# A change to a kernel

A Trainium2 kernel in raw Bass for eight cores. Each change is traced through the code before it is run; then its result is given, and at the end why.

## The inputs

From the reference program:

~~~python
D_MODEL = 1024
BATCH = 32
SEQ = 2048
DEPTH = 4
DEC_BATCH = 8
DEC_SEQ = 32
PAST_LEN = 2048
CHUNK = 64
N_MIXERS = 2
EXPAND = 2
E_A = EXPAND * D_MODEL
E_B = EXPAND * D_MODEL
CONV_W = 3
POOL_WINDOWS = (2, 4, 8, 16)
N_POOL_GROUPS = len(POOL_WINDOWS)
G_B = E_B // N_POOL_GROUPS
POOL_HIST = max(POOL_WINDOWS) - 1
P_DIM = 256
N_A = (DEPTH + 1) // 2
N_B = DEPTH // 2
EPS = 1e-6
kernel_name = "hybrid_conv_pool_stream_step"
def setup_inputs(seed: int = 0) -> dict:
    key = jax.random.key(seed)
    ks = jax.random.split(key, 20)
    f32 = jnp.float32
    nrm = lambda k, s, sc: jax.random.normal(k, s, f32) * sc
    return {
        "x_prompt": nrm(ks[0], (BATCH, SEQ, D_MODEL), 1.0),
        "x_sample": nrm(ks[1], (DEC_BATCH, DEC_SEQ, D_MODEL), 1.0),
        "state_conv": nrm(ks[2], (N_A, DEC_BATCH, CONV_W - 1, E_A), 1.0),
        "state_pool": nrm(ks[3], (N_B, DEC_BATCH, POOL_HIST, E_B), 1.0),
        "p_prompt": nrm(ks[4], (DEPTH, BATCH, SEQ, P_DIM), 1.0),
        "p_sample": nrm(ks[5], (DEPTH, DEC_BATCH, DEC_SEQ, P_DIM), 1.0),
        "norm_g": 1.0 + nrm(ks[6], (DEPTH, D_MODEL), 0.05),
        "w_in_a": nrm(ks[7], (N_A, D_MODEL, 4 * E_A), D_MODEL ** -0.5),
        "conv_w_a": nrm(ks[8], (N_A, CONV_W, E_A), CONV_W ** -0.5),
        "w_out_a": nrm(ks[9], (N_A, E_A, D_MODEL), 0.5 * E_A ** -0.5),
        "w_in_b": nrm(ks[10], (N_B, D_MODEL, 2 * E_B), D_MODEL ** -0.5),
        "w_grp_b": nrm(ks[11], (N_B, N_POOL_GROUPS, G_B, G_B), G_B ** -0.5),
        "scale_b": 1.0 + nrm(ks[12], (N_B, E_B), 0.1),
        "w_out_b": nrm(ks[13], (N_B, E_B, D_MODEL), 0.5 * E_B ** -0.5),
        "w_pe": nrm(ks[14], (DEPTH, P_DIM, D_MODEL), P_DIM ** -0.5),
        "w_pg": nrm(ks[15], (DEPTH, D_MODEL, D_MODEL), D_MODEL ** -0.5),
        "final_g": 1.0 + nrm(ks[16], (D_MODEL,), 0.05),
    }
~~~

## The kernel

This version passes the check below. Parts that the changes do not touch are left out, as marked.

~~~python
import numpy as np
import concourse.bass as bass
import concourse.mybir as mybir
from concourse.bass_utils import run_bass_kernel_spmd
F32 = mybir.dt.float32
BF16 = mybir.dt.bfloat16
AF = mybir.ActivationFunctionType
ALU = mybir.AluOpType
NCORE = 8
D = 1024
NC_D = 8
E = 2048
NC_E = 16
DEPTH = 4
SEQ = 2048
TP = 1024
TS = 32
# ... lines 18 to 24 stand in the diff
NROW = 8
STAGGER = True
WARM_A = 10
WARM_B = 18
C_G = 0
# ... lines 30 to 35 left out
def weight_blocks():
    src, cac = [], []
    for l in range(DEPTH):
        if l % 2 == 0:
            for j in range(NC_E):
                src.append(("ain", l, j, 4096))
        else:
# ... lines 43 to 54 stand in the diff
    for kind, l, idx, n in blocks:
        off[(kind, l, idx)] = (pos, n)
        pos += n
    return off, pos
SRC, CAC = weight_blocks()
SOFF, WTOT = offsets(SRC)
COFF, CTOT = offsets(CAC)
# ... lines 62 to 66 left out
class Buf:
    __slots__ = ("w", "r")
    def __init__(self):
        self.w = None
        self.r = []
class Gen:
    ENG = ("pe", "act", "dve", "pool", "sp")
    def __init__(self, sem_handles):
        self.free_sems = list(sem_handles)
        self.ops = {e: [] for e in self.ENG}
        self.seen = {e: {} for e in self.ENG}
        self.prog = {e: self.new_sem() for e in ("pe", "act", "dve", "pool")}
        self.dma_sems = []
    def new_sem(self):
        return Sem(self.free_sems.pop(0))
    def new_dma_sem(self):
        s = self.new_sem()
        self.dma_sems.append(s)
        return s
    def _wait(self, e, ev):
        s, v = ev
        own = self.prog.get(e)
        if s is own:
            if e == "pe":
                return
            if v < s.n - 1:
                return
        if self.seen[e].get(s, 0) >= v:
            return
        self.seen[e][s] = v
        self.ops[e].append(("wait", s, v))
    def _deps(self, e, reads, writes):
        for b in reads:
            if b.w is not None:
                self._wait(e, b.w)
        for b in writes:
            if b.w is not None:
                self._wait(e, b.w)
            for ev in b.r:
                self._wait(e, ev)
    @staticmethod
    def _mark(ev, reads, writes):
        s = ev[0]
        for b in reads:
            b.r = [x for x in b.r if x[0] is not s] + [ev]
        for b in writes:
            b.w = ev
            b.r = []
    def emit(self, e, fn, reads=(), writes=(), inc=True):
        self._deps(e, reads, writes)
        s = self.prog[e]
        if inc:
            s.n += 1
            ev = (s, s.n)
            self.ops[e].append(("ins", fn, s, 1))
        else:
            ev = (s, s.n + 1)
            self.ops[e].append(("ins", fn, None, 0))
        self._mark(ev, reads, writes)
    def dma(self, q, out_ap, in_ap, sem, reads=(), writes=()):
        self._deps(q, reads, writes)
        if sem.n > 0:
            self._wait(q, (sem, sem.n))
        sem.n += 16
        ev = (sem, sem.n)
        self.ops[q].append(("ins", (lambda eng: eng.dma_start(out=out_ap, in_=in_ap)), sem, 16))
        self._mark(ev, reads, writes)
    def finish(self, q="sp"):
        for s in self.dma_sems:
            if s.n > 0:
                self._wait(q, (s, s.n))
    def replay(self, e, eng):
        for op in self.ops[e]:
            if op[0] == "wait":
                eng.wait_ge(op[1].h, op[2])
            else:
# ... lines 143 to 150 stand in the diff
        if scale is not None:
            kw["scale"] = scale
        if bias is not None:
            kw["bias"] = bias
        self.emit("act", (lambda a: a.activation(out=out, in_=in_, func=func, **kw)), reads, writes)
    def tt(self, out, in0, in1, op, reads, writes):
        self.emit("dve", (lambda v: v.tensor_tensor(out=out, in0=in0, in1=in1, op=op)), reads, writes)
    def stt(self, out, in0, scalar, in1, op0, op1, reads, writes):
# ... lines 159 to 166 left out
    def memset(self, e, ap, val, writes):
        self.emit(e, (lambda v: v.memset(ap, val)), (), writes)
class Tile:
    def __init__(self, T, x_src, p_src, y_dst, first, last, is_prompt, st_out):
        self.T = T
        self.x_src = x_src
        self.p_src = p_src
        self.y_dst = y_dst
        self.first = first
# ... lines 176 to 178 left out
        self.segs = [(s, min(512, T - s)) for s in range(0, T, 512)]
def build_program():
# ... lines 181 to 189 left out
    wst = dt("wst", [128, WTOT], F32, kind="ExternalInput").ap()
    yp = dt("yp", [NTILE_P, 128, NC_D, 2, 512], F32, kind="ExternalOutput").ap()
    ys = dt("ys", [128, NC_D, TS], F32, kind="ExternalOutput").ap()
    cop = dt("cop", [4, 128, 2, NC_E, 2], F32, kind="ExternalOutput").ap()
    pop = dt("pop", [128, 2, 2, 8 * NLAST], F32, kind="ExternalOutput").ap()
    cos = dt("cos", [128, 2, NC_E, 2], F32, kind="ExternalOutput").ap()
    wcache = dt("wcache", [128, CTOT], BF16, kind="Internal").ap()
    import contextlib
    with contextlib.ExitStack() as es:
        sb = lambda name, shape, dtp: es.enter_context(nc.sbuf_tensor(name, shape, dtp))
# ... lines 200 to 232 stand in the diff
        sq_b = [Buf() for _ in range(4)]
# ... lines 234 to 247 stand in the diff
        s_p = [g.new_dma_sem(), g.new_dma_sem()]
        s_yo = [g.new_dma_sem() for _ in range(NC_D)]
        s_c = g.new_dma_sem()
        s_sti = [g.new_dma_sem(), g.new_dma_sem()]
        s_pst = [g.new_dma_sem(), g.new_dma_sem()]
        s_sto = [g.new_dma_sem(), g.new_dma_sem()]
        s_wb = [g.new_dma_sem() for _ in range(NSLOT)]
        cache_b = {k: Buf() for k in COFF}
# ... lines 256 to 269 stand in the diff
        cxs.rows, cxs.row_b = rows_s, [[Buf(), Buf()] for _ in range(NROW)]
# ... lines 271 to 277 stand in the diff
        def next_bank():
            b = state["bank"]
            while b in state["hold"]:
                b = (b + 1) % 8
            state["bank"] = (b + 1) % 8
            return b
        def take_slot():
            i = state["blk"]
            state["blk"] = i + 1
            return i % NSLOT
        def next_block(kind, l, idx):
            key = (kind, l, idx)
            if state["replay"]:
                k_, s_ = state["log"].pop(0)
                assert k_ == key, (k_, key)
                return s_
# ... lines 294 to 335 stand in the diff
            k = l // 2
            T = tile.T
            rd = tuple(b for c in range(NC_D) for b in tile.cx.xb_b[c])
            o = tile.lastpos * 15
            g.act(hlast[:, k, :, o:o + 15], tile.cx.xb[:, :, T - 15:T], AF.Copy, rd, (hlast_b[k],))
        def pool_states(l):
            k = l // 2
            for gi in range(4):
                s = next_block("bw", l, gi)
                bk = next_bank()
# ... lines 346 to 350 left out
                rb_ = (row_b[gi // 2][0], row_b[gi // 2][1])
                o = (gi % 2) * 4 * NLAST
                g.act(rows[:, gi // 2, o:o + 4 * NLAST], ps[:, bk, 0:4 * NLAST], AF.Copy, (bank_b[bk],), rb_)
                if gi % 2 == 1:
                    g.dma("sp", pop[:, k, gi // 2, :], rows[:, gi // 2, 0:8 * NLAST], s_pst[gi // 2], reads=rb_)
        def cc(idx):
            return cst[:, idx:idx + 1]
        def hs(tile, c, si, n):
            return tile.cx.Hf[tile.hb][:, 2 * c + si, 0:n]
        def hfull(tile, c):
            if tile.T == TP:
                return tile.cx.Hf[tile.hb][:, 2 * c:2 * c + 2, :]
# ... lines 363 to 372 stand in the diff
            return (tile.cx.row_b[6 + tile.hb][0], tile.cx.row_b[6 + tile.hb][1])
# ... lines 374 to 396 stand in the diff
            bks = [next_bank() for _ in tile.segs]
            state["hold"] |= set(bks)
            return {"tile": tile, "banks": bks, "set": sset}
        def sq_idx(ss, c):
            return ss["set"] * 2 + (c % 2)
        def stats_act(ss, c):
            tile = ss["tile"]
# ... lines 404 to 431 stand in the diff
            rows, row_b = tile.cx.rows, tile.cx.row_b
            r4 = (row_b[4][0], row_b[4][1])
            cs, n = tile.segs[si]
            bk = ss["banks"][si]
            g.act(rows[:, 4, cs:cs + n], ps[:, bk, 0:n], AF.Ln, (bank_b[bk], eps_b), r4,
                  scale=1.0 / D, bias=epsb[:, 0:1])
            g.act(rr(tile, cs, n), rows[:, 4, cs:cs + n], AF.Exp, r4, rrB(tile), scale=-0.5)
# ... lines 439 to 447 left out
        def stats_end(ss):
            tile = ss["tile"]
            rows, row_b = tile.cx.rows, tile.cx.row_b
            r4 = (row_b[4][0], row_b[4][1])
            for si, (cs, n) in enumerate(tile.segs):
                bk = ss["banks"][si]
                g.act(rows[:, 4, cs:cs + n], ps[:, bk, 0:n], AF.Ln, (bank_b[bk], eps_b),
                      r4, scale=1.0 / D, bias=epsb[:, 0:1])
            for si, (cs, n) in enumerate(tile.segs):
                g.act(rr(tile, cs, n), rows[:, 4, cs:cs + n], AF.Exp, r4, rrB(tile), scale=-0.5)
            state["hold"] -= set(ss["banks"])
        def norm_apply_seg(tile, l, si):
            xb, xb_b = tile.cx.xb, tile.cx.xb_b
            if si >= len(tile.segs):
                return
# ... lines 463 to 469 stand in the diff
        def norm_apply_jobs(tile, l, si):
            xb, xb_b = tile.cx.xb, tile.cx.xb_b
# ... lines 472 to 485 stand in the diff
                state["side"].pop(0)()
        def flush_side():
            while state["side"]:
                state["side"].pop(0)()
        def mixer_a(tile, l, staggered):
            xb, xb_b = tile.cx.xb, tile.cx.xb_b
            rows, row_b = tile.cx.rows, tile.cx.row_b
            HALF = tile.cx.HALF
            k = l // 2
            T = tile.T
            cp = tile.cpar
# ... lines 497 to 504 left out
            def unit_a(j, si, s, kc_outer, hook=None):
# ... lines 506 to 512 left out
                bks = [next_bank() for _ in range(4)]
# ... lines 514 to 526 left out
                acc = rows[:, 4, ho:ho + n]
                gz = rows[:, 5, ho:ho + n]
                g.act(hh, ps[:, bh, 0:n], AF.Copy, (bank_b[bh],), (row_b[2][hp],))
                g.tt(rows[:, vr, 2 + cs:2 + cs + n], ps[:, bc, 0:n], hh, ALU.mult,
                     (bank_b[bc], row_b[2][hp]), vbufs)
                g.act(szv, ps[:, bz, 0:n], AF.Silu, (bank_b[bz],), (row_b[3][hp],))
                g.tt(gz, ps[:, bb, 0:n], szv, ALU.mult, (bank_b[bb], row_b[3][hp]), (row_b[5][hp],))
                cw = C_CW + (k * 3) * 16 + j
                g.act(acc, rows[:, vr, cs:cs + n], AF.Copy, vbufs + (cst_b,), (row_b[4][hp],), scale=cc(cw))
                g.stt(acc, rows[:, vr, cs + 1:cs + 1 + n], cc(cw + 16), acc, ALU.mult, ALU.add,
# ... lines 537 to 543 stand in the diff
                s0 = next_block("ain", l, 0)
                hist(0)
                s1 = next_block("ain", l, 1)
                hist(1)
                unit_a(0, 0, s0, not staggered, hook=(lambda: run_pending(1)) if staggered else None)
                run_pending()
                unit_a(1, 0, s1, False)
# ... lines 551 to 563 left out
        def mixer_b(tile, l, staggered, fold):
            xb, xb_b = tile.cx.xb, tile.cx.xb_b
            rows, row_b = tile.cx.rows, tile.cx.row_b
# ... lines 567 to 591 left out
            def rb(i):
                return (row_b[i][0], row_b[i][1])
            def u_cons(j, banks):
# ... lines 595 to 620 left out
                if tile.is_prompt and tile.first:
                    g.tt(rows[:, dr, 16:16 + nf], fix[:, 0:nf], rows[:, ur, 16:16 + nf], ALU.subtract,
                         (fix_b,) + ub, db)
                if tile.is_prompt and not tile.last:
                    g.act(cpool[:, pc, k, j, 1:16], rows[:, ur, T + 1:T + 16], AF.Copy, ub, (cpool_b[pc][k],))
            def z_cons(j, banks):
                zr = 4 + j % 2
                dr = 2 + j % 2
# ... lines 629 to 635 stand in the diff
            for gi in range(4):
                if fold:
                    if gi < 3:
                        folded[gi + 1] = fold_group(l, gi + 1)
                    su = folded[gi]
                else:
                    su = next_block("bu", l, gi)
# ... lines 643 to 658 left out
                if gi == 0 and tile.last:
                    keep_last(tile, l)
                for jj in range(jj0, 4):
                    u_cons(j + jj, proj_pe(su, jj, range(ns)))
                    z_cons(j + jj, proj_pe(sz, jj, range(ns)))
# ... lines 664 to 689 stand in the diff
            hp = u % 2
            ho = hp * HALF
            bg = next_bank()
            sl = spg[m // 4]
            m4 = m % 4
            for kc in range(NC_D):
                g.mm(ps[:, bg, 0:n], wr[:, sl, (kc * 4 + m4) * 128:(kc * 4 + m4 + 1) * 128],
                     xb[:, kc, cs:cs + n], kc == 0, kc == NC_D - 1,
                     (wr_b[sl], xb_b[kc][si]), (bank_b[bg],), flag=(kc == NC_D - 1))
# ... lines 699 to 712 stand in the diff
            ssc = stats_begin(tile, 0)
            units = [(si, m) for si in range(2) for m in range(NC_D)]
            naq = []
            for idx, (si, m) in enumerate(units):
                gate_unit(tile, l, m, si, spg, spe)
                if idx >= 1:
                    a_si, a_m = units[idx - 1]
# ... lines 720 to 735 left out
            def tail_b():
                norm_apply_seg(tile, l + 1, 1)
            state["pending"] += [tail_a, tail_b]
        def gate(tile, l, nxt):
            xb, xb_b = tile.cx.xb, tile.cx.xb_b
# ... lines 741 to 747 stand in the diff
            ssn = None
            for m in range(NC_D):
                if nxt is not None and m == 4:
                    ssn = stats_begin(nxt, 1)
                for si, (cs, n) in enumerate(tile.segs):
                    u = tile.cx.unit
                    tile.cx.unit = u + 1
                    hp = u % 2
                    ho = hp * HALF
                    bg = next_bank()
                    sl = spg[m // 4]
                    m4 = m % 4
                    for kc in range(NC_D):
                        g.mm(ps[:, bg, 0:n], wr[:, sl, (kc * 4 + m4) * 128:(kc * 4 + m4 + 1) * 128],
                             xb[:, kc, cs:cs + n], kc == 0, kc == NC_D - 1,
                             (wr_b[sl], xb_b[kc][si]), (bank_b[bg],), flag=(kc == NC_D - 1))
# ... lines 764 to 777 stand in the diff
                    stats_pe(ssc, m - 2)
                if ssn is not None:
                    if m >= 5:
                        stats_pe(ssn, 2 * (m - 5))
                        stats_pe(ssn, 2 * (m - 5) + 1)
# ... lines 783 to 792 left out
            if tile.T == TP:
                keep_warm(WARM_B)
            if ssn is not None:
                stats_end(ssn)
            stats_end(ssc)
        def final_job(tile, c):
# ... lines 799 to 806 stand in the diff
                co = tile.st_out
                cp = tile.cpar
                g.dma("sp", co, cconv[:, cp, :, :, :], s_sto[0], reads=(cconv_b[cp][0], cconv_b[cp][1]))
            return job
        ptiles = []
        for ti in range(NTILE_P):
            tl = Tile(TP, xp[ti], [pp[ti, l] for l in range(DEPTH)], yp[ti], ti % 2 == 0, ti % 2 == 1, True,
# ... lines 814 to 836 stand in the diff
                state["replay"] = False
            state["logging"] = False
            for _ in gc:
                raise AssertionError("co-tile generator out of sync")
        def mixer(tile, l, stg):
            return mixer_a(tile, l, stg) if l % 2 == 0 else mixer_b(tile, l, stg, tile is ptiles[0])
# ... lines 843 to 854 left out
        for i, tile in enumerate(ptiles):
            nxt = ptiles[i + 1] if i + 1 < len(ptiles) else None
            co = smp if i == len(ptiles) - 1 else None
            mark("tile start")
            for l in range(DEPTH):
                stg = (l > 0) and stag(tile)
                if l > 0 and not stg:
                    norm_apply(tile, l)
# ... lines 863 to 881 stand in the diff
                if last_l and nxt is not None:
                    for c in range(NC_D):
                        load_x(nxt, c)
                    if nxt.first:
                        init_carries(nxt)
                mark("L%d gate" % l)
                state["logging"] = co is not None
# ... lines 889 to 934 left out
def _kc_split(W):
    K, M = W.shape
    return W.reshape(K // 128, 128, M).transpose(1, 0, 2)
def build_wstream(w_in_a, w_out_a, w_in_b, w_grp_b, w_out_b, w_pe, w_pg):
    out = np.empty((128, WTOT), dtype=np.float32)
    for kind, l, idx, n in SRC:
        k = l // 2
        if kind == "bT":
            blk = _kc_split(np.ascontiguousarray(w_in_b[k][:, idx * 512:(idx + 1) * 512].T))
        elif kind == "ain":
            W = _kc_split(w_in_a[k]).reshape(128, 8, 4, 16, 128)
            blk = W[:, :, :, idx, :]
        elif kind == "bw":
            W = _kc_split(w_in_b[k]).reshape(128, 8, 2, 4, 4, 128)
            blk = W[:, :, 0, idx]
        elif kind == "bz":
            W = _kc_split(w_in_b[k]).reshape(128, 8, 2, 4, 4, 128)
            blk = W[:, :, 1, idx]
        elif kind == "bg":
# ... lines 954 to 960 stand in the diff
            blk = _kc_split(w_pe[l])
        o = SOFF[(kind, l, idx)][0]
        out[:, o:o + n] = np.ascontiguousarray(blk).reshape(128, n)
    return out
def kernel(x_prompt, x_sample, state_conv, state_pool, p_prompt, p_sample, norm_g,
           w_in_a, conv_w_a, w_out_a, w_in_b, w_grp_b, scale_b, w_out_b, w_pe, w_pg, final_g):
    f = lambda a: np.asarray(a, dtype=np.float32)
# ... lines 968 to 973 left out
    wst = build_wstream(f(w_in_a), f(w_out_a), f(w_in_b), f(w_grp_b), f(w_out_b), f(w_pe), f(w_pg))
# ... lines 975 to 997 left out
    R = res.results
# ... lines 999 to 1016 left out
~~~

## The check

Each version is built for the chip and then run in the instruction-level simulator with its race detector on. The run must end, and the outputs must be finite and agree with the reference within bounds. A version can fail by a data race, a semaphore race, a deadlock, NaN or inf, wrong values, a read of memory that it has not written, or a refusal by the build. The simulator fills memory that was never written with NaN and refuses most reads of bytes that still belong to an earlier tile.

## Change 1, to the kernel above

~~~diff
--- before.py
+++ after.py
@@ -18,7 +18,7 @@
 NTILE_P = 8
 EPS = 1e-6
 WINDOWS = (2, 4, 8, 16)
-NSLOT = 7
+NSLOT = 5
 WBLK = 4096
 ROWW = 1040
 HALF = 520
@@ -43,12 +43,13 @@
             for gi in range(4):
                 src += [("bT", l, gi, 4096), ("bg", l, gi, 2048), ("bz", l, gi, 4096), ("bw", l, gi, 4096)]
                 cac.append(("bu", l, gi, 4096))
-        for mb in range(4):
-            src.append(("out", l, mb, 4096))
+        for q in range(8):
+            src.append(("out", l, q, 2048))
+            cac.append(("out", l, q, 4096))
         for mb in range(2):
             src.append(("pg", l, mb, 4096))
         src.append(("pe", l, 0, 2048))
-    cac += [b for b in src if b[0] not in ("bT", "bg", "bw")]
+    cac += [b for b in src if b[0] not in ("bT", "bg", "bw", "out")]
     return src, cac
 def offsets(blocks):
     off, pos = {}, 0
@@ -143,8 +144,8 @@
                 ins = op[1](eng)
                 if op[2] is not None:
                     ins.then_inc(op[2].h, op[3])
-    def mm(self, out, lhsT, rhs, start, stop, reads, writes, flag):
-        self.emit("pe", (lambda t: t.matmul(out, lhsT, rhs, start=start, stop=stop)),
+    def mm(self, out, lhsT, rhs, start, stop, reads, writes, flag, skip=False):
+        self.emit("pe", (lambda t: t.matmul(out, lhsT, rhs, start=start, stop=stop, skip_group_check=skip)),
                   reads, writes, inc=flag)
     def act(self, out, in_, func, reads, writes, scale=None, bias=None):
         kw = {}
@@ -200,33 +201,33 @@
         BUF = [sb("bufA", [128, NC_E, TP], BF16), sb("bufB", [128, NC_E, TP], BF16)]
         Hf = [b_.bitcast(F32) for b_ in BUF]
         xb = sb("xb", [128, NC_D, TP], BF16)
-        pb = sb("pb", [128, 2, 2, TP], BF16)
+        pb = sb("pb", [128, 2, TP], BF16)
         wr = sb("wr", [128, NSLOT, WBLK], BF16)
         sq = sb("sq", [128, 4, 2, 512], BF16)
         rows = sb("rows", [128, NROW, ROWW], F32)
         cst = sb("cstt", [128, NCONST], F32)
         cconv = sb("cconv", [128, 2, 2, NC_E, 2], F32)
-        cpool = sb("cpool", [128, 3, 2, NC_E, 16], F32)
+        cpool = sb("cpool", [128, 2, 2, NC_E, 16], F32)
+        yT = sb("yT", [128, 3, 8, 512], BF16)
         hsb = sb("hsb", [128, 2, NC_E, 15], BF16)
         hlast = sb("hlast", [128, 2, NC_D, NLAST], BF16)
         sini = sb("sini", [128, 2], F32)
-        ones = sb("ones", [128, 128], BF16)
+        ones = sb("ones", [128, 512], BF16)
         epsb = sb("epsb", [128, 1], F32)
         fix = sb("fix", [128, 16], F32)
-        junk = sb("junk", [128, 512], BF16)
         SW = 64
         BUF_s = [sb("bufAs", [128, NC_E, SW], BF16), sb("bufBs", [128, NC_E, SW], BF16)]
         Hf_s = [b_.bitcast(F32) for b_ in BUF_s]
         xb_s = sb("xbs", [128, NC_D, SW], BF16)
-        pb_s = sb("pbs", [128, 2, 2, SW], BF16)
+        pb_s = sb("pbs", [128, 2, SW], BF16)
         sq_s = sb("sqs", [128, 4, 2, SW], BF16)
         rows_s = sb("rowss", [128, NROW, 96], F32)
         fix_s = sb("fixs", [128, 16], F32)
         ps = es.enter_context(nc.psum_tensor("ps", [128, 8, 512], F32))
-        sem_handles = [es.enter_context(nc.semaphore("s%d" % i)) for i in range(48)]
+        sem_handles = [es.enter_context(nc.semaphore("s%d" % i)) for i in range(54)]
         block = es.enter_context(nc.Block())
         g = Gen(sem_handles)
-        P = [[Buf() for _ in range(NC_D)] for _ in range(2)]
+        R = [[[Buf(), Buf()] for _ in range(NC_E)] for _ in range(2)]
         xb_b = [[Buf(), Buf()] for _ in range(NC_D)]
         pb_b = [Buf(), Buf()]
         wr_b = [Buf() for _ in range(NSLOT)]
@@ -234,14 +235,15 @@
         row_b = [[Buf(), Buf()] for _ in range(NROW)]
         cst_b = Buf()
         cconv_b = [[Buf(), Buf()], [Buf(), Buf()]]
-        cpool_b = [[Buf(), Buf()] for _ in range(3)]
+        cpool_b = [[Buf(), Buf()] for _ in range(2)]
+        yT_b = [[Buf()], [Buf()], [Buf(), Buf()]]
+        s_f = [g.new_dma_sem() for _ in range(4)]
         hsb_b = Buf()
         hlast_b = [Buf(), Buf()]
         sini_b = [Buf(), Buf()]
         ones_b = Buf()
         eps_b = Buf()
         fix_b = Buf()
-        junk_b = Buf()
         bank_b = [Buf() for _ in range(8)]
         s_w = [g.new_dma_sem() for _ in range(NSLOT)]
         s_x = [g.new_dma_sem() for _ in range(NC_D)]
@@ -256,14 +258,14 @@
         class Cx:
             pass
         cxp = Cx()
-        cxp.BUF, cxp.Hf, cxp.P = BUF, Hf, P
+        cxp.BUF, cxp.Hf, cxp.R = BUF, Hf, R
         cxp.xb, cxp.xb_b, cxp.pb, cxp.pb_b, cxp.s_p = xb, xb_b, pb, pb_b, s_p
         cxp.sq, cxp.sq_b, cxp.rows, cxp.row_b = sq, sq_b, rows, row_b
         cxp.fix, cxp.fix_b = fix, fix_b
         cxp.HALF, cxp.unit = HALF, 0
         cxs = Cx()
         cxs.BUF, cxs.Hf = BUF_s, Hf_s
-        cxs.P = [[Buf() for _ in range(NC_D)] for _ in range(2)]
+        cxs.R = [[[Buf(), Buf()] for _ in range(NC_E)] for _ in range(2)]
         cxs.xb, cxs.xb_b = xb_s, [[Buf(), Buf()] for _ in range(NC_D)]
         cxs.pb, cxs.pb_b, cxs.s_p = pb_s, [Buf(), Buf()], [g.new_dma_sem(), g.new_dma_sem()]
         cxs.sq, cxs.sq_b = sq_s, [Buf() for _ in range(4)]
@@ -271,7 +273,7 @@
         cxs.fix, cxs.fix_b = fix_s, Buf()
         cxs.HALF, cxs.unit = 48, 0
         state = {"bank": 0, "blk": 0, "hold": set(), "side": [], "pending": [],
-                 "log": [], "logging": False, "replay": False, "cached": set()}
+                 "log": [], "logging": False, "replay": False, "cached": set(), "plain": False}
         def mark(label):
             MARKS.append((label, g.prog["pe"].n, g.prog["act"].n, g.prog["dve"].n,
                           sum(1 for o in g.ops["pe"] if o[0] == "ins")))
@@ -294,42 +296,58 @@
             s = take_slot()
             if key in state["cached"]:
                 off, n = COFF[key]
-                g.dma("pool", wr[:, s, 0:n], wcache[:, off:off + n], s_w[s], reads=(cache_b[key],),
+                o0 = 512 if (kind == "out" and not state["plain"]) else 0
+                g.dma("pool", wr[:, s, o0:n], wcache[:, off + o0:off + n], s_w[s], reads=(cache_b[key],),
                       writes=(wr_b[s],))
             else:
                 off, n = SOFF[key]
-                first_rd = tuple(P[0][c] for c in range(NC_D)) if state["blk"] == 1 else ()
+                first_rd = tuple(b_ for r_ in R[0] for b_ in r_) if state["blk"] == 1 else ()
                 g.dma("pool", wr[:, s, 0:n], wst[:, off:off + n], s_w[s], reads=first_rd, writes=(wr_b[s],))
+                if kind == "out":
+                    wino_sums(s)
                 if key in COFF:
                     to_cache(key, s)
             if state["logging"]:
                 state["log"].append((key, s))
             return s
+        def wino_sums(s):
+            def pc(p):
+                return wr[:, s, p * 512:(p + 1) * 512]
+            wb = (wr_b[s],)
+            g.tt(pc(4), pc(0), pc(3), ALU.add, wb, wb)
+            g.tt(pc(6), pc(1), pc(0), ALU.subtract, wb, wb)
+            g.tt(pc(5), pc(4), pc(1), ALU.subtract, wb, wb)
+            g.tt(pc(7), pc(2), pc(5), ALU.subtract, wb, wb)
         def to_cache(key, s):
             off, n = COFF[key]
             g.dma("sp", wcache[:, off:off + n], wr[:, s, 0:n], s_wb[s], reads=(wr_b[s],), writes=(cache_b[key],))
             state["cached"].add(key)
         def fold_group(l, gi):
             k = l // 2
-            st = next_block("bT", l, gi)
-            sg = next_block("bg", l, gi)
+            par = gi % 2
+            tb, gb = yT_b[par][0], yT_b[2][par]
+            wT = yT[:, par, :, :]
+            wg = yT[:, 2, par * 4:par * 4 + 4, :]
+            o, n = SOFF[("bT", l, gi)]
+            g.dma("pool", wT, wst[:, o:o + n], s_f[par], writes=(tb,))
+            o, n = SOFF[("bg", l, gi)]
+            g.dma("pool", wg, wst[:, o:o + n], s_f[2 + par], writes=(gb,))
             s = take_slot()
             for kc in range(NC_D):
                 bk = next_bank()
                 for c in range(4):
-                    g.mm(ps[:, bk, 0:512], wr[:, st, c * 1024 + kc * 128:c * 1024 + (kc + 1) * 128],
-                         wr[:, sg, c * 512:(c + 1) * 512], c == 0, c == 3,
-                         (wr_b[st], wr_b[sg]), (bank_b[bk],), flag=(c == 3))
+                    g.mm(ps[:, bk, 0:512], yT[:, par, 2 * c + kc // 4, (kc % 4) * 128:(kc % 4 + 1) * 128],
+                         yT[:, 2, par * 4 + c, :], c == 0, c == 3, (tb, gb), (bank_b[bk],), flag=(c == 3))
                 g.act(wr[:, s, kc * 512:(kc + 1) * 512], ps[:, bk, 0:512], AF.Copy, (bank_b[bk],), (wr_b[s],))
             bk = next_bank()
             for jj in range(4):
                 for c in range(4):
-                    g.mm(ps[:, bk, jj * 16:jj * 16 + 15], wr[:, sg, c * 512 + jj * 128:c * 512 + (jj + 1) * 128],
+                    g.mm(ps[:, bk, jj * 16:jj * 16 + 15], yT[:, 2, par * 4 + c, jj * 128:(jj + 1) * 128],
                          hsb[:, k, gi * 4 + c, :], c == 0, c == 3,
-                         (wr_b[sg], hsb_b), (bank_b[bk],), flag=(c == 3))
+                         (gb, hsb_b), (bank_b[bk],), flag=(c == 3))
             for jj in range(4):
-                g.act(cpool[:, 2, k, gi * 4 + jj, 1:16], ps[:, bk, jj * 16:jj * 16 + 15], AF.Copy, (bank_b[bk],),
-                      (cpool_b[2][k],))
+                g.act(cpool[:, 1, k, gi * 4 + jj, 1:16], ps[:, bk, jj * 16:jj * 16 + 15], AF.Copy, (bank_b[bk],),
+                      (cpool_b[1][k],))
             to_cache(("bu", l, gi), s)
             return s
         def keep_last(tile, l):
@@ -363,10 +381,14 @@
             return tile.cx.Hf[tile.hb][:, 2 * c, 0:tile.T]
         def yv(tile, j, cs, n):
             return tile.cx.BUF[1 - tile.hb][:, j, cs:cs + n]
-        def hB(tile, c):
-            return tile.cx.P[tile.hb][c]
-        def yB(tile, j):
-            return tile.cx.P[1 - tile.hb][j // 2]
+        def hB(tile, c, si=None):
+            r_ = tile.cx.R[tile.hb]
+            if si is None:
+                return tuple(r_[2 * c] + r_[2 * c + 1])
+            return tuple(r_[2 * c + si])
+        def yB(tile, j, si=None):
+            r_ = tile.cx.R[1 - tile.hb][j]
+            return tuple(r_) if si is None else (r_[si],)
         def rr(tile, cs, n):
             return tile.cx.rows[:, 6 + tile.hb, cs:cs + n]
         def rrB(tile):
@@ -374,23 +396,21 @@
         g.dma("sp", cst[:, :], cstd, s_c, writes=(cst_b,))
         g.memset("dve", ones[:, :], 1.0, (ones_b,))
         g.memset("dve", epsb[:, :], EPS, (eps_b,))
-        g.memset("dve", junk[:, :], 1.0, (junk_b,))
         g.memset("dve", rows[:, :, :], 0.0, [b for r in row_b for b in r])
-        g.memset("dve", cpool[:, 2, :, :, :], 0.0, cpool_b[2])
+        g.memset("dve", cpool[:, 1, :, :, :], 0.0, cpool_b[1])
         g.dma("pool", hsb[:, :, :, :], spi, s_sti[1], writes=(hsb_b,))
         g.memset("dve", rows_s[:, :, :], 0.0, [b for r in cxs.row_b for b in r])
         def load_p(tile, l):
             pb, pb_b, s_p = tile.cx.pb, tile.cx.pb_b, tile.cx.s_p
-            par = l % 2
-            g.dma("pool", pb[:, par, :, 0:tile.T], tile.p_src[l], s_p[par], writes=(pb_b[par],))
+            g.dma("pool", pb[:, :, 0:tile.T], tile.p_src[l], s_p[0], writes=(pb_b[0],))
         def load_x(tile, c):
-            g.dma("sp", hfull(tile, c), tile.x_src[:, c], s_x[c], writes=(hB(tile, c),))
+            g.dma("sp", hfull(tile, c), tile.x_src[:, c], s_x[c], writes=hB(tile, c))
         def init_carries(tile):
             cp = tile.cpar
             if tile.is_prompt:
                 for k in range(2):
                     g.memset("dve", cconv[:, cp, k, :, :], 0.0, (cconv_b[cp][k],))
-                    g.memset("dve", cpool[:, cp, k, :, :], 0.0, (cpool_b[cp][k],))
+                    g.memset("dve", cpool[:, 0, k, :, :], 0.0, (cpool_b[0][k],))
             else:
                 g.dma("sp", cconv[:, cp, :, :, :], sci, s_sti[0], writes=(cconv_b[cp][0], cconv_b[cp][1]))
         def stats_begin(tile, sset):
@@ -404,28 +424,28 @@
             sq, sq_b = tile.cx.sq, tile.cx.sq_b
             qi = sq_idx(ss, c)
             out = sq[:, qi, :, :] if tile.T == TP else sq[:, qi, 0, 0:tile.T]
-            g.act(out, hfull(tile, c), AF.Square, (hB(tile, c),), (sq_b[qi],))
+            g.act(out, hfull(tile, c), AF.Square, hB(tile, c), (sq_b[qi],))
         def stats_pe(ss, c):
             tile = ss["tile"]
             sq, sq_b = tile.cx.sq, tile.cx.sq_b
             qi = sq_idx(ss, c)
             for si, (cs, n) in enumerate(tile.segs):
                 bk = ss["banks"][si]
-                g.mm(ps[:, bk, 0:n], ones[:, :], sq[:, qi, si, 0:n], c == 0, c == NC_D - 1,
+                g.mm(ps[:, bk, 0:n], ones[:, 0:128], sq[:, qi, si, 0:n], c == 0, c == NC_D - 1,
                      (ones_b, sq_b[qi]), (bank_b[bk],), flag=True)
         def stats_act_seg(ss, c, si):
             tile = ss["tile"]
             sq, sq_b = tile.cx.sq, tile.cx.sq_b
             qi = sq_idx(ss, c)
             cs, n = tile.segs[si]
-            g.act(sq[:, qi, si, 0:n], hs(tile, c, si, n), AF.Square, (hB(tile, c),), (sq_b[qi],))
+            g.act(sq[:, qi, si, 0:n], hs(tile, c, si, n), AF.Square, hB(tile, c, si), (sq_b[qi],))
         def stats_pe_seg(ss, c, si):
             tile = ss["tile"]
             sq, sq_b = tile.cx.sq, tile.cx.sq_b
             qi = sq_idx(ss, c)
             cs, n = tile.segs[si]
             bk = ss["banks"][si]
-            g.mm(ps[:, bk, 0:n], ones[:, :], sq[:, qi, si, 0:n], c == 0, c == NC_D - 1,
+            g.mm(ps[:, bk, 0:n], ones[:, 0:128], sq[:, qi, si, 0:n], c == 0, c == NC_D - 1,
                  (ones_b, sq_b[qi]), (bank_b[bk],), flag=True)
         def stats_end_seg(ss, si):
             tile = ss["tile"]
@@ -463,7 +483,7 @@
             cs, n = tile.segs[si]
             for c in range(NC_D):
                 g.stt(xb[:, c, cs:cs + n], hs(tile, c, si, n), cc(C_G + l * 8 + c), rr(tile, cs, n),
-                      ALU.mult, ALU.mult, (hB(tile, c), cst_b) + rrB(tile), (xb_b[c][si],))
+                      ALU.mult, ALU.mult, hB(tile, c, si) + (cst_b,) + rrB(tile), (xb_b[c][si],))
         def norm_apply(tile, l):
             for si in range(len(tile.segs)):
                 norm_apply_seg(tile, l, si)
@@ -472,14 +492,14 @@
             cs, n = tile.segs[si]
             def mk(c):
                 return lambda: g.stt(xb[:, c, cs:cs + n], hs(tile, c, si, n), cc(C_G + l * 8 + c), rr(tile, cs, n),
-                                     ALU.mult, ALU.mult, (hB(tile, c), cst_b) + rrB(tile), (xb_b[c][si],))
+                                     ALU.mult, ALU.mult, hB(tile, c, si) + (cst_b,) + rrB(tile), (xb_b[c][si],))
             return [mk(c) for c in range(NC_D)]
         def keep_warm(nmm):
             if nmm <= 0:
                 return
             bk = next_bank()
             for i in range(nmm):
-                g.mm(ps[:, bk, 0:512], ones[:, :], junk[:, :], True, True, (ones_b, junk_b), (bank_b[bk],),
+                g.mm(ps[:, bk, 0:512], ones[:, 0:128], ones[:, :], True, True, (ones_b,), (bank_b[bk],),
                      flag=(i == nmm - 1))
         def pop_side():
             if state["side"]:
@@ -537,7 +557,7 @@
                       vbufs + (cst_b, row_b[4][hp]), (row_b[4][hp],))
                 g.stt(acc, rows[:, vr, cs + 2:cs + 2 + n], cc(cw + 32), acc, ALU.mult, ALU.add,
                       vbufs + (cst_b, row_b[4][hp]), (row_b[4][hp],))
-                g.tt(yv(tile, j, cs, n), acc, gz, ALU.mult, (row_b[4][hp], row_b[5][hp]), (yB(tile, j),))
+                g.tt(yv(tile, j, cs, n), acc, gz, ALU.mult, (row_b[4][hp], row_b[5][hp]), yB(tile, j, si))
                 pop_side()
             j0 = 0
             if staggered or len(tile.segs) == 2:
@@ -629,7 +649,7 @@
                 for si, (cs, n) in enumerate(tile.segs):
                     g.act(rows[:, zr, cs:cs + n], ps[:, banks[si], 0:n], AF.Silu, (bank_b[banks[si]],), rb(zr))
                 g.stt(yv(tile, j, 0, T), rows[:, dr, 16:16 + T], cc(C_SC + k * 16 + j), rows[:, zr, 0:T],
-                      ALU.mult, ALU.mult, rb(dr) + rb(zr) + (cst_b,), (yB(tile, j),))
+                      ALU.mult, ALU.mult, rb(dr) + rb(zr) + (cst_b,), yB(tile, j))
             folded = {}
             if fold:
                 folded[0] = fold_group(l, 0)
@@ -664,26 +684,104 @@
                 yield
         def out_proj(tile, l):
             xb, xb_b = tile.cx.xb, tile.cx.xb_b
-            for mb in range(4):
-                s = next_block("out", l, mb)
-                for m2 in range(2):
-                    m = mb * 2 + m2
-                    for si, (cs, n) in enumerate(tile.segs):
-                        bk = next_bank()
-                        for kc in range(NC_E):
-                            g.mm(ps[:, bk, 0:n], wr[:, s, (kc * 2 + m2) * 128:(kc * 2 + m2 + 1) * 128],
-                                 yv(tile, kc, cs, n), kc == 0, kc == NC_E - 1,
-                                 (wr_b[s], yB(tile, kc)), (bank_b[bk],), flag=(kc == NC_E - 1))
-                        g.tt(hs(tile, m, si, n), ps[:, bk, 0:n], hs(tile, m, si, n), ALU.add,
-                             (bank_b[bk], hB(tile, m)), (hB(tile, m),))
-                        g.act(xb[:, m, cs:cs + n], hs(tile, m, si, n), AF.Copy, (hB(tile, m),), (xb_b[m][si],))
+            def blocks(q):
+                return [next_block("out", l, 2 * q), next_block("out", l, 2 * q + 1)]
+            def wt(sl, piece, i):
+                s = sl[i // 4]
+                o = piece * 512 + (i % 4) * 128
+                return wr[:, s, o:o + 128], wr_b[s]
+            def to_xb(m, si):
+                cs, n = tile.segs[si]
+                g.act(xb[:, m, cs:cs + n], hs(tile, m, si, n), AF.Copy, hB(tile, m, si), (xb_b[m][si],))
+            def add_h(m, si, bk):
+                cs, n = tile.segs[si]
+                g.tt(hs(tile, m, si, n), ps[:, bk, 0:n], hs(tile, m, si, n), ALU.add,
+                     (bank_b[bk],) + hB(tile, m, si), hB(tile, m, si))
+            if len(tile.segs) == 1:
+                n = tile.T
+                for pr in range(2):
+                    sls = {q: blocks(q) for q in (2 * pr, 2 * pr + 1)}
+                    for q, sl in sls.items():
+                        for m2 in range(2):
+                            bk = next_bank()
+                            for kc in range(NC_E):
+                                w, wb = wt(sl, ((1, 2), (0, 3))[m2][kc % 2], kc // 2)
+                                g.mm(ps[:, bk, 0:n], w, yv(tile, kc, 0, n), kc == 0, kc == NC_E - 1,
+                                     (wb,) + yB(tile, kc, 0), (bank_b[bk],), flag=(kc == NC_E - 1))
+                            add_h(2 * q + m2, 0, bk)
+                            to_xb(2 * q + m2, 0)
+                    yield
+                return
+            yb = tile.cx.BUF[1 - tile.hb]
+            B11, B12 = yb[:, 0:NC_E:2, 0:512], yb[:, 0:NC_E:2, 512:1024]
+            B21, B22 = yb[:, 1:NC_E:2, 0:512], yb[:, 1:NC_E:2, 512:1024]
+            b11 = tuple(b for i in range(8) for b in yB(tile, 2 * i, 0))
+            b12 = tuple(b for i in range(8) for b in yB(tile, 2 * i, 1))
+            b21 = tuple(b for i in range(8) for b in yB(tile, 2 * i + 1, 0))
+            b22 = tuple(b for i in range(8) for b in yB(tile, 2 * i + 1, 1))
+            T1, T2, T4 = yT[:, 0, :, :], yT[:, 1, :, :], yT[:, 2, :, :]
+            t1, t2, t4 = tuple(yT_b[0]), tuple(yT_b[1]), tuple(yT_b[2])
+            def rhs(which, i):
+                if which == 1:
+                    return yv(tile, 2 * i, 0, 512), yB(tile, 2 * i, 0)
+                if which == 2:
+                    return yv(tile, 2 * i + 1, 0, 512), yB(tile, 2 * i + 1, 0)
+                if which == 3:
+                    return yv(tile, 2 * i + 1, 512, 512), yB(tile, 2 * i + 1, 1)
+                if which == 7:
+                    return yv(tile, 2 * i, 512, 512), yB(tile, 2 * i, 1)
+                ti = {5: 0, 6: 1, 4: 2}[which]
+                return yT[:, ti, i, :], tuple(yT_b[ti])
+            piece = {1: 1, 2: 2, 3: 7, 4: 3, 5: 4, 6: 5, 7: 6}
+            def prod(which, sl, bk, start, lo=0, hi=8):
+                for i in range(lo, hi):
+                    w, wb = wt(sl, piece[which], i)
+                    r_, rb_ = rhs(which, i)
+                    g.mm(ps[:, bk, 0:512], w, r_, start and i == 0, i == 7, (wb,) + rb_, (bank_b[bk],),
+                         flag=(i == 7), skip=True)
+            for pr in range(2):
+                q0, q1 = 2 * pr, 2 * pr + 1
+                s0, s1 = blocks(q0), blocks(q1)
+                A0, A1, D0, D1 = next_bank(), next_bank(), next_bank(), next_bank()
+                if pr == 0:
+                    g.tt(T1, B12, B11, ALU.subtract, b12 + b11, t1)
+                    g.tt(T2, B22, T1, ALU.subtract, b22 + t1, t2)
+                    prod(1, s0, A0, True, 0, 7)
+                    prod(1, s1, A1, True, 0, 7)
+                    prod(2, s0, D0, True, 0, 7)
+                    prod(1, s0, A0, True, 7, 8)
+                    prod(1, s1, A1, True, 7, 8)
+                    prod(2, s0, D0, True, 7, 8)
+                else:
+                    prod(1, s0, A0, True)
+                    prod(1, s1, A1, True)
+                    prod(2, s0, D0, True)
+                prod(2, s1, D1, True)
+                add_h(2 * q0, 0, A0)
+                add_h(2 * q1, 0, A1)
+                if pr == 0:
+                    g.tt(B12, B22, B12, ALU.subtract, b22 + b12, b12)
+                    g.tt(T4, B21, T2, ALU.subtract, b21 + t2, t4)
+                add_h(2 * q0, 0, D0)
+                to_xb(2 * q0, 0)
+                add_h(2 * q1, 0, D1)
+                to_xb(2 * q1, 0)
+                C0, C1 = next_bank(), next_bank()
+                for which, bks, st, adds in ((6, (A0, A1), False, ((0, 1),)), (5, (C0, C1), True, ((1, 1),)),
+                                             (7, (A0, A1), False, ((1, 1),)), (4, (A0, A1), False, ((1, 0),)),
+                                             (3, (C0, C1), False, ((0, 1),))):
+                    for q, sl, bk in ((q0, s0, bks[0]), (q1, s1, bks[1])):
+                        prod(which, sl, bk, st)
+                        for m2, si in adds:
+                            add_h(2 * q + m2, si, bk)
+                            if which in (7, 4, 3):
+                                to_xb(2 * q + m2, si)
                 yield
         def gate_unit(tile, l, m, si, spg, spe):
             xb, xb_b = tile.cx.xb, tile.cx.xb_b
             rows, row_b = tile.cx.rows, tile.cx.row_b
             pb, pb_b, s_p = tile.cx.pb, tile.cx.pb_b, tile.cx.s_p
             HALF = tile.cx.HALF
-            par = l % 2
             cs, n = tile.segs[si]
             u = tile.cx.unit
             tile.cx.unit = u + 1
@@ -699,14 +797,14 @@
             be = next_bank()
             for kc in range(2):
                 g.mm(ps[:, be, 0:n], wr[:, spe, (kc * 8 + m) * 128:(kc * 8 + m + 1) * 128],
-                     pb[:, par, kc, cs:cs + n], kc == 0, kc == 1,
-                     (wr_b[spe], pb_b[par]), (bank_b[be],), flag=(kc == 1))
+                     pb[:, kc, cs:cs + n], kc == 0, kc == 1,
+                     (wr_b[spe], pb_b[0]), (bank_b[be],), flag=(kc == 1))
             gt = rows[:, 2, ho:ho + n]
             tv = rows[:, 3, ho:ho + n]
             g.act(gt, ps[:, bg, 0:n], AF.Sigmoid, (bank_b[bg],), (row_b[2][hp],))
             g.tt(tv, ps[:, be, 0:n], gt, ALU.mult, (bank_b[be], row_b[2][hp]), (row_b[3][hp],))
             g.tt(hs(tile, m, si, n), hs(tile, m, si, n), tv, ALU.add,
-                 (hB(tile, m), row_b[3][hp]), (hB(tile, m),))
+                 hB(tile, m, si) + (row_b[3][hp],), hB(tile, m, si))
         def gate_staggered(tile, l):
             spg = [next_block("pg", l, 0), next_block("pg", l, 1)]
             spe = next_block("pe", l, 0)
@@ -741,7 +839,6 @@
             rows, row_b = tile.cx.rows, tile.cx.row_b
             pb, pb_b, s_p = tile.cx.pb, tile.cx.pb_b, tile.cx.s_p
             HALF = tile.cx.HALF
-            par = l % 2
             spg = [next_block("pg", l, 0), next_block("pg", l, 1)]
             spe = next_block("pe", l, 0)
             ssc = stats_begin(tile, 0)
@@ -764,14 +861,14 @@
                     be = next_bank()
                     for kc in range(2):
                         g.mm(ps[:, be, 0:n], wr[:, spe, (kc * 8 + m) * 128:(kc * 8 + m + 1) * 128],
-                             pb[:, par, kc, cs:cs + n], kc == 0, kc == 1,
-                             (wr_b[spe], pb_b[par]), (bank_b[be],), flag=(kc == 1))
+                             pb[:, kc, cs:cs + n], kc == 0, kc == 1,
+                             (wr_b[spe], pb_b[0]), (bank_b[be],), flag=(kc == 1))
                     gt = rows[:, 2, ho:ho + n]
                     tv = rows[:, 3, ho:ho + n]
                     g.act(gt, ps[:, bg, 0:n], AF.Sigmoid, (bank_b[bg],), (row_b[2][hp],))
                     g.tt(tv, ps[:, be, 0:n], gt, ALU.mult, (bank_b[be], row_b[2][hp]), (row_b[3][hp],))
                     g.tt(hs(tile, m, si, n), hs(tile, m, si, n), tv, ALU.add,
-                         (hB(tile, m), row_b[3][hp]), (hB(tile, m),))
+                         hB(tile, m, si) + (row_b[3][hp],), hB(tile, m, si))
                 if m >= 1:
                     stats_act(ssc, m - 1)
                 if m >= 2:
@@ -799,8 +896,8 @@
             def job():
                 for si, (cs, n) in enumerate(tile.segs):
                     g.stt(hs(tile, c, si, n), hs(tile, c, si, n), cc(C_FG + c), rr(tile, cs, n),
-                          ALU.mult, ALU.mult, (hB(tile, c), cst_b) + rrB(tile), (hB(tile, c),))
-                g.dma("sp", tile.y_dst[:, c], hfull(tile, c), s_yo[c], reads=(hB(tile, c),))
+                          ALU.mult, ALU.mult, hB(tile, c, si) + (cst_b,) + rrB(tile), hB(tile, c, si))
+                g.dma("sp", tile.y_dst[:, c], hfull(tile, c), s_yo[c], reads=hB(tile, c))
             return job
         def state_out_job(tile):
             def job():
@@ -814,23 +911,28 @@
                       cop[ti // 2])
             tl.hb = ti % 2
             tl.cpar = (ti // 2) % 2
-            tl.ppar = tl.cpar
+            tl.ppar = 0
             tl.lastpos = ti // 2
             tl.cx = cxp
             ptiles.append(tl)
         smp = Tile(TS, xs, [psm[l] for l in range(DEPTH)], ys, True, True, False, cos)
         smp.hb = 0
         smp.cpar = 0
-        smp.ppar = 2
+        smp.ppar = 1
         smp.lastpos = 4
         smp.cx = cxs
-        def run(gm, gc):
+        def run(gm, gc, first=None):
             if gc is None:
                 for _ in gm:
-                    pass
+                    if first is not None:
+                        first()
+                        first = None
                 return
             state["logging"] = True
             for _ in gm:
+                if first is not None:
+                    first()
+                    first = None
                 state["replay"] = True
                 while state["log"]:
                     next(gc)
@@ -863,19 +965,19 @@
                 if co is not None and l > 0:
                     norm_apply(co, l)
                 mark("L%d mixer" % l)
-                run(mixer(tile, l, stg), mixer(co, l, False) if co is not None else None)
+                def ld():
+                    if l > 0 or i > 0:
+                        load_p(tile, l)
+                    if co is not None and l > 0:
+                        load_p(co, l)
+                state["plain"] = co is not None
+                run(mixer(tile, l, stg), mixer(co, l, False) if co is not None else None, ld)
                 assert not state["pending"]
                 flush_side()
                 if l % 2 == 1 and co is not None:
                     pool_states(l)
                 if i == len(ptiles) - 2 and l == 0:
                     prep_tile(smp)
-                if l + 1 < DEPTH:
-                    load_p(tile, l + 1)
-                    if co is not None:
-                        load_p(co, l + 1)
-                elif nxt is not None:
-                    load_p(nxt, 0)
                 mark("L%d out" % l)
                 run(out_proj(tile, l), out_proj(co, l) if co is not None else None)
                 last_l = (l == DEPTH - 1)
@@ -954,7 +1056,8 @@
             blk = _kc_split(w_grp_b[k][idx])
         elif kind == "out":
             Wo = w_out_a[k] if l % 2 == 0 else w_out_b[k]
-            blk = _kc_split(Wo).reshape(128, 16, 4, 2, 128)[:, :, idx]
+            W = _kc_split(Wo).reshape(128, 8, 2, 4, 2, 128)[:, 4 * (idx % 2):4 * (idx % 2) + 4, :, idx // 2]
+            blk = np.stack([W[:, :, 0, 1], W[:, :, 0, 0], W[:, :, 1, 0], W[:, :, 1, 1]], axis=1)
         elif kind == "pg":
             blk = _kc_split(w_pg[l]).reshape(128, 8, 2, 4, 128)[:, :, idx]
         elif kind == "pe":
~~~

### Trace

1. Hunks in order.
- `NSLOT` 7 to 5.
- "out" blocks: 8 of 2048 in `SRC`, 4096 in `CAC`.
- `mm` gains `skip_group_check`.
- SBUF: `pb`, `pb_s` single, `cpool` 2 deep, new `yT`, `ones` 512 wide, `junk` gone, 54 semaphores, `P` becomes `R[b][row][half]`.
- `yT_b`, `s_f`; `cx.R`; `state["plain"]`.
- `next_block` with `o0` and `wino_sums`; `fold_group` stages in `yT`, writes `cpool[:, 1]`.
- `hB`, `yB` over `R`; `load_p`, `init_carries`, stats, norm, `keep_warm` and mixers follow.
- `out_proj` becomes seven products in six banks, with a plain path.
- Gate and `final_job` follow; `ppar` 0 or 1; `run(first)`; `load_p` moved.
- New host layout of "out".

2. Space, bytes per partition. BUF 65536, xb 16384, pb 4096, wr 40960, sq 8192, rows 33280, cconv 512, cpool 4096, yT 24576, hsb 960, sini 8, ones 1024, epsb 4, fix 64, BUF_s 4096, xb_s 1024, pb_s 256, sq_s 1024, rows_s 3072, fix_s 64: 209228. The Trainium skill, "SBUF — State Buffer", gives about 208 KiB usable, about 212,800, so about 3,600 remain for `hlast` and `cstt`. `lastpos` reaches 4, so `NLAST` is at least 75 and `hlast` at least 2400. The printed uses of `cc` need 32+96+32+8 = 168 floats, 672 bytes. About 500 bytes are left over. `NLAST` and `NCONST` are left out. Growth over the passing version is 1536 bytes. It fits on the printed sizes, narrowly.

3. Semaphores: 4 engine + 4 `s_f` + 5 + 8 + 2 + 8 + 1 + 2 + 2 + 2 + 5 + 2 = 45 of 54.

4. Weight pieces. The reshape is [p, i, kpar, q, m2, 128]. Stacked: piece 0 = (k0, m1) = A21, 1 = A11, 2 = (k1, m0) = A12, 3 = A22. `wino_sums`: pc4 = A21+A22 = S1, pc6 = A11−A21 = S3, pc5 = S1−A11 = S2, pc7 = A12−S2 = S4. Block `2q` holds i 0..3 and `2q+1` holds i 4..7, matching `sl[i // 4]`. All four ops read and write `wr_b[s]`, so the first waits for the DMA, each later one for its predecessor, and `to_cache` for the last. All 4096 columns are written before caching.

5. Is the algebra right? T1 = B12−B11, T2 = B22−T1, B12 becomes B22−B12 = T3, and T4 = B21−T2, the negated form. `piece` pairs P3 = S4·B22, P4 = A22·T4, P5 = S1·T1, P6 = S2·T2, P7 = S3·T3.
- (m2 0, si 0) gets bank A = P1 and bank D = P2.
- A becomes P1+P6 and goes to (0,1). C = P5 goes to (1,1).
- A becomes P1+P6+P7 and completes (1,1).
- A plus P4 gives (1,0).
- C becomes P5+P3 and completes (0,1).
These are the four Winograd sums. `to_xb` fires on 7, 4 and 3, each the last add of its quadrant. On `pr == 1` the T tiles and the overwritten B12 are reused unchanged, as required.

6. Does accumulation survive the reads in between? The Trainium skill, "PSUM — Partial Sum Buffer", states that `last_mm` changes nothing, that only TensorE alters the written bits, and that a synchronised read of a partial sum is allowed. It warns that a `first_mm` clears the whole bank. A0, A1, D0, D1, C0, C1 are six consecutive `next_bank()` results, each started once, so no start lands in an open bank. `prod(6, s0, A0, False)` writes `bank_b[A0]` and so waits for the DVE `add_h` in `b.r`. Each `add_h` waits for the `i == 7` matmul, which increments. One PSUM input per `tt`.

7. Split products on `pr == 0`. The three runs `0, 7` carry event n+1, raised by `prod(1, s0, A0, True, 7, 8)`, which comes later on PE; matmuls complete in program order. Nothing on another engine is emitted between them, so no wait sits on an increment that depends on it. `start and i == 0` is false at i = 7, so the partial sums stand.

8. DVE neighbours. Let T1 = n+1, T2 = n+2 (waits for T1), adds n+3 and n+4, T3 = n+5, T4 = n+6. T3 overwrites B12 that T1 read; T1 finished before T2 began. T4 reads T2 with the wait skipped, three ops later. The Trainium skill, "VectorE: DVE Perf Modes", warns of stale same-engine reads and states that one intervening DVE op removes them. On `pr == 1`, `add_h(.., D0)` follows `add_h(.., A0)` at v = s.n − 1, so the wait is emitted. PE reads of T3 list `yB(tile, 2 * i, 1)` and wait for n+5.

9. Is piece 0 read unloaded? With `o0 = 512` only `prod` runs, and `piece` holds values 1 to 7. The plain path reads piece 0 for m2 = 1, even kc. It runs only for `smp`, when `plain` is true and `o0 = 0`. Its table ((1,2),(0,3)) is A11, A12, A21, A22, as step 4 lays out.

10. Five slots. A pair takes four blocks, slots s..s+3; the next takes s+4, s, s+1, s+2, each DMA waiting on `wr_b` readers already emitted. With `co`, the log after each `yield` holds keys 4pr..4pr+3, and the plain path pops them in that order before its own `yield`, ahead of any refill. In the fold, `folded[1]` sees bz0, `folded[2]`, bz1 taken before its last use, three of five; the "bz" fetch is left out. The gate holds three.

11. `fold_group`. Old column `c*1024 + kc*128` maps to row `2c + kc//4`, column `(kc%4)*128`: c = 3, kc = 7 gives 7·512+384 = 3968 = 3072+896. The casting DMAs run on pool, and the element counts match (4096, 2048), a 2-D source into a 3-D view. `tb` and `gb` are the `t1`, `t2`, `t4` objects, so the DMA in layer 1 waits for the PE readers of layer 0, and the later T writes wait for the fold matmuls.

12. `R` mapping. fp32 row `2c+si` covers the whole bf16 row, and `hB(c, si)` returns both halves; `yv(j, cs, n)` covers half `si`. `load_x(nxt, c)` writes four entries and waits on their PE and DVE readers. Bytes and records coincide.

13. Single `pb`. `load_p(tile, l)` is emitted at the first mixer `yield`, after gate l−1 recorded its reads on `pb_b[0]`, and gate l waits for it. The removed block covered l ≥ 1 and the next tile's layer 0; `ld` covers both. The first loads for tile 0 and `smp` are left out.

14. `cpool`. Index 0 is zeroed by `init_carries(nxt)` after the layer 3 mixer of the odd tile, ordered by `cpool_b[0][k]`. Index 1 is memset and filled by the fold, and only `smp` has `ppar = 1`. `ones` is memset over all 512 columns before `keep_warm` reads it.

15. Weighing. No step reaches a certain fault. Possible ones, in order met: a build refusal on the thin space margin or the DMA shape of step 11, then extra bf16 rounding in S and T against unseen bounds. The riskiest new access is the resumed accumulation into A0 after a DVE read, closed by the `bank_b[bk]` write in `prod`. The forecast is a pass.

Verdict before the run: it passes the check (chance of passing: 70 in 100).

### Result

The version failed with a data race.

~~~text
RaceCondition: Single-core race (core 0)
READ(yT) without proper synchronization with prior op WRITE(yT) which is DVE instruction #203, but this READ is only synchronized with DVE instructions through #202.
Prior Instruction I-59543 : DVE TensorTensor out=[dt.bfloat16@yT_set+4096:[[12288, 128], [1, 4096]]] in=[dt.bfloat16@bufB_set+1536:[[16384, 128], [2048, 8], [1, 512]], dt.bfloat16@yT_set:[[12288, 128], [1, 4096]]] op=AluOpType.subtract  update:S[s2]++1
Current Instruction I-59550 : DVE TensorTensor out=[dt.bfloat16@yT_set+8192:[[12288, 128], [1, 4096]]] in=[dt.bfloat16@bufB_set+1024:[[16384, 128], [2048, 8], [1, 512]], dt.bfloat16@yT_set+4096:[[12288, 128], [1, 4096]]] op=AluOpType.subtract  update:S[s2]++1
~~~

## Trying a fix

DVE instruction #203 (I-59543) writes T2 at yT element 4096; I-59550 computes T4 at 8192 and reads T2. Both belong to `pr == 0` of `out_proj`. Numbering T1 as n+1, T2 is n+2, two `add_h` calls n+3 and n+4, and T3 n+5. At T4, `s.n` is n+5 and `v` is n+2, so `if v < s.n - 1` drops the wait. The last own wait was T2's for T1, #202. The change's T4 line exposes the guard: distance in the queue is no semaphore ordering. The D0 and D1 adds to h repeat it: they need n+3 at `s.n` n+6 and n+4 at n+7. Every uncovered own-engine dependency needs a wait or an explicit drain, except between this kernel's matmuls on PE. Removing the guard in `_wait` supplies all three; `seen` still drops covered ones.

~~~diff
--- before.py
+++ after.py
@@ -90,6 +90,4 @@
         if s is own:
             if e == "pe":
-                return
-            if v < s.n - 1:
                 return
         if self.seen[e].get(s, 0) >= v:
~~~

T4 now waits for n+2, and the D0 and D1 adds for n+3 and n+4. Each added wait names an earlier instruction of the same engine, whose printed emissions all increment, so it cannot deadlock. PE still returns early, because its events may lie ahead. No memory or semaphore is added. The remaining risk is a fault after this one: bf16 rounding in the Winograd sums, or ordering in left-out lines. That leaves a pass likely. Chance of passing: 77 in 100.

The patched version passed the check.

The run confirms that the patched lines satisfy the race detector and the value bounds (not run on a chip). The patch cures the fault: T4 now waits for T2. It also orders more than was needed. "Every uncovered own-engine dependency needs a wait" goes past the message, which shows only a read after a write; the removed guard also skipped waits for `b.r`. The D0 and D1 adds were not tested alone.

## Why change 1 failed

The rule comes from the message: on DVE a same-engine read after write with neither a wait nor an explicit drain between them does not count as ordered through distance in the queue.

The skip also stood in the passing kernel. In the printed `unit_a`, the wait for `gz` is skipped, but the same `tt` waits for the later `acc` write, a higher count on that semaphore.

The page that step 8 cites measured that one intervening DVE op removes the stale read, though it adds that AWS's compiler demands a semaphore. With three intervening ops, likely only the checker objects (not run on a chip).

The trace in hindsight. Step 8 reached the pair, "T4 reads T2 with the wait skipped, three ops later", and closed it on the chip measurement that one intervening DVE op suffices. It assumed, unchecked, that the race detector accepts distance in place of a wait. The count is also off: T4 is four ops later, with three between.

Step 8 checked `add_h(.., D0)` only on `pr == 1`, where the wait is emitted. On `pr == 0` the D0 and D1 adds skip theirs. These are likely further races of the same kind; no run showed them, and the patched version closes them too.

Step 15 named the wrong riskiest access. Its possible faults (space, DMA shape, rounding) stand unchanged in the patched version, so they do not fail the check. The sums of steps 2 and 3 recount correctly.

To carry over. Where a hand-written dependency tracker skips same-engine waits beyond a fixed distance, check each new read of that engine's own earlier write for a wait, direct or through another engine, that reaches the writer's count. Intervening instructions alone did not satisfy this race detector.
